# A change to a kernel

A Trainium2 kernel in raw Bass. Each change is traced through the code before it is run; then its result is given, and at the end why.

## The inputs

From the reference program:

~~~python
D_MODEL = 2048
BATCH = 1
SEQ = 256
DEPTH = 2
HEAD_DIM = 128
N_ATTN_HEADS = D_MODEL // (2 * HEAD_DIM)
N_CONV_GROUPS = D_MODEL // (2 * HEAD_DIM)
D_ATTN = N_ATTN_HEADS * HEAD_DIM
D_CONV = N_CONV_GROUPS * HEAD_DIM
D_MIX = D_ATTN + D_CONV
D_IN = 3 * D_ATTN + 3 * D_CONV
SPLIT_POINTS = (D_ATTN, 2 * D_ATTN, 3 * D_ATTN, 3 * D_ATTN + D_CONV, 3 * D_ATTN + 2 * D_CONV)
D_FF = 4 * D_MODEL
CONV_WIDTH = 3
DILATED_CONFIGS = ((128, 1), (512, 4), (2048, 16))
BAND_BLOCK = 128
ROPE_THETA = 10000.0
DEEPNORM_ALPHA = (2 * DEPTH) ** 0.25
DEEPNORM_BETA = (8 * DEPTH) ** -0.25
MOD_SCALE = 0.1
LN_EPS = 1e-5
RMS_EPS = 1e-6
NEG_INF = -1e30
kernel_name = "hymba_dilated_attn_shortconv_deepnorm_adaln"
_drawn_inputs = setup_inputs
def setup_inputs(seed: int = 0) -> dict:
    key = jax.random.key(seed)
    ks = jax.random.split(key, 16)
    f32 = jnp.float32
    col_scale = jnp.ones((D_IN,), f32).at[2 * D_ATTN:3 * D_ATTN].set(DEEPNORM_BETA)
    return {
        "x": jax.random.normal(ks[0], (BATCH, SEQ, D_MODEL), f32),
        "c": jax.random.normal(ks[1], (BATCH, D_MODEL), f32),
        "w_in": jax.random.normal(ks[2], (DEPTH, D_MODEL, D_IN), f32) * (D_MODEL ** -0.5) * col_scale,
        "conv_w": jax.random.normal(ks[3], (DEPTH, CONV_WIDTH, D_CONV), f32) * (CONV_WIDTH ** -0.5),
        "mix_norm_g": 1.0 + 0.02 * jax.random.normal(ks[4], (DEPTH, D_MIX), f32),
        "w_out": jax.random.normal(ks[5], (DEPTH, D_MIX, D_MODEL), f32) * (D_MIX ** -0.5) * DEEPNORM_BETA,
        "w_mod": jax.random.normal(ks[6], (DEPTH, D_MODEL, 6 * D_MODEL), f32) * (D_MODEL ** -0.5) * MOD_SCALE,
        "b_mod": 0.01 * jax.random.normal(ks[7], (DEPTH, 6 * D_MODEL), f32),
        "ln1_g": 1.0 + 0.02 * jax.random.normal(ks[8], (DEPTH, D_MODEL), f32),
        "ln1_b": 0.01 * jax.random.normal(ks[9], (DEPTH, D_MODEL), f32),
        "w_ff1": jax.random.normal(ks[10], (DEPTH, D_MODEL, D_FF), f32) * (D_MODEL ** -0.5) * DEEPNORM_BETA,
        "w_ff2": jax.random.normal(ks[11], (DEPTH, D_FF, D_MODEL), f32) * (D_FF ** -0.5) * DEEPNORM_BETA,
        "ln2_g": 1.0 + 0.02 * jax.random.normal(ks[12], (DEPTH, D_MODEL), f32),
        "ln2_b": 0.01 * jax.random.normal(ks[13], (DEPTH, D_MODEL), f32),
    }
def setup_inputs(seed=0):
    import zlib
    import numpy as np
    out = dict(_drawn_inputs(seed))
    spreads = {}
    factors = {'mix_norm_g': 5.493, 'ln1_b': 3.199, 'ln2_b': 3.284}
    for name, (base, spread) in spreads.items():
        noise = np.random.default_rng([zlib.crc32(name.encode()), seed]).standard_normal(out[name].shape)
        drawn = base * np.exp(spread * noise) if base else spread * noise
        out[name] = __import__('jax').numpy.asarray(drawn.astype(out[name].dtype))
    for name, factor in factors.items():
        out[name] = (out[name] * factor).astype(out[name].dtype)
    return out
~~~

## The kernel

This version passes the check below. Parts that the changes do not touch are left out, as marked.

~~~python
from contextlib import ExitStack
import numpy as np
import concourse.bass as bass
from concourse import mybir
F32 = mybir.dt.float32
F32R = mybir.dt.float32r
ALU = mybir.AluOpType
ACT = mybir.ActivationFunctionType
AX_X = mybir.AxisListType.X
P = 128
D = 2048
SEQ = 256
T = SEQ // P
DEPTH = 2
HEADS = 8
FF = 4 * D
LN_EPS, RMS_EPS, NEG_INF = 1e-5, 1e-6, -1e30
ALPHA = float((2 * DEPTH) ** 0.25)
SCALE = float(P) ** -0.5
KC = D // P
GK = 2
GROUPS = KC // GK
# ... lines 23 to 28 stand in the diff
BLOCKS = FF // D
U_LAYER = U_MIX + 2 * BLOCKS * (D // NCOL)
SLAB = 1024
SC = SLAB // P
# ... lines 33 to 39 stand in the diff
MOD_LAYER = MIX_SLABS + 8
HEAD_AT = [[20 + 24 * g + 2 * h for h in range(4)] for g in range(2)]
Q_AT = [10, 34]
K_AT = [18, 42]
O_AT = [35, 59]
Z_AT = [66, 90]
# ... lines 46 to 52 stand in the diff
    def add(name, count):
        nonlocal n
        at[name] = n
        n += count
    for layer in range(DEPTH):
        modded = layer < DEPTH - 1
        if layer == 0:
            add("start", START_SLABS)
        add(("fill", 2 * layer), 8)
        side = []
        for g in range(2):
            side += [(Q_AT[g], "q", 2, g), (K_AT[g], "k", 2, g), (O_AT[g], "o", 2, g)]
            side += [(HEAD_AT[g][h] + 3, "p", 1, 4 * g + h) for h in range(4)]
            side += [(Z_AT[g], "z", 2, g), (B_AT[g], "b", 2, g), (R_AT[g], "r", 2, g)]
        side += [(p, "red", 1, i) for i, p in enumerate(RED_AT)] + [(GATE_AT, "gate", 4, 0)]
        for _, name, count, i in sorted(side):
            add((name, layer, i), count)
        add(("red", layer, 5), 1)
        add(("fill", 2 * layer + 1), 8)
        add(("loop", layer), 3 * (8 + 2 * modded))
        add(("last h0", layer), 2)
        add(("last gate", layer), 4)
        add(("last h1", layer), 6)
        if modded:
            add(("last red", layer), 2)
    return at
def build(nc, x, cond_c, ln_cols, w_in, w_out, w_ff1, w_ff2, w_mod, b_mod, conv_w, mix_g, ln1_g, ln1_b,
          ln2_g, ln2_b, cos, sin, mask, ident, out):
    JOB = transpose_jobs()
    ctx = ExitStack()
    with ctx:
        def sb(name, shape, dt=F32):
# ... lines 85 to 91 stand in the diff
        u_lo = sb("u_lo", [P, KC, SEQ], F32R)
        m_hi = sb("m_hi", [P, KC, SEQ], F32R)
# ... lines 94 to 100 stand in the diff
        utmp = Z[:, 0:1024].rearrange("p (s n) -> p s n", s=2)
        hid = Z[:, 1024:2048].rearrange("p (t n) -> p t n", t=T)
        lngb = Z[:, 4096:8192].rearrange("p (s a n) -> p s a n", s=4, a=2)
        acc = Z[:, 4096:8192].rearrange("p (t n) -> p t n", t=T)
        S = Z[:, 0:768].rearrange("p (s n) -> p s n", s=2)
        PT = Z[:, 768:1536].rearrange("p (s n) -> p s n", s=2)
        rtmp = Z[:, 1536:2048]
# ... lines 108 to 123 left out
        mod_col = sb("mod_col", [P, SLABS * SC])
        mod_b = sb("mod_b", [P, SLABS * SC])
        mixg = sb("mixg", [P, DEPTH * KC])
        cw = sb("cw", [P, DEPTH * 3 * 8])
        cc_in = sb("cc_in", [P, KC])
        cc_e = sb("cc_e", [P, KC])
        cond = sb("cond", [P, KC])
        lnc = sb("lnc", [P, DEPTH * 4 * KC])
        u_scale = sb("u_scale", [P, KC])
        u_shift = sb("u_shift", [P, KC])
# ... lines 134 to 137 left out
        rst = sb("rst", [P, 8])
        nt = sb("nt", [P, 8])
        nmu = sb("nmu", [P, T])
        mx = sb("mx", [P, 2])
        nmx = sb("nmx", [P, 2, 2])
        rsum = sb("rsum", [P, 8])
        rinv = sb("rinv", [P, 8])
        ssq = sb("ssq", [P, 8])
        banks = [ctx.enter_context(nc.psum_tensor(f"bank{i}", [P, NCOL], F32)) for i in range(8)]
        pacc = [banks[0:2], banks[2:4]]
        tb = banks[4:6]
# ... lines 149 to 157 stand in the diff
        pair_used = sem("pair_used")
        mod_used = sem("mod_used")
        cond_exp = sem("cond_exp")
        cond_ready = sem("cond_ready")
        ones_ready = sem("ones_ready")
        acc_read = [sem(f"acc_read{i}") for i in range(2)]
        t_done = sem("t_done")
        t_read = [sem(f"t_read{i}") for i in range(2)]
        split_hi = sem("split_hi")
        split_ready = sem("split_ready")
        s_done = sem("s_done")
        s_read = sem("s_read")
        o_done = sem("o_done")
        o_read = sem("o_read")
        max_ready = sem("max_ready")
        exp_ready = sem("exp_ready")
        rope_ready = sem("rope_ready")
        rinv_ready = sem("rinv_ready")
        o_ready = sem("o_ready")
        var_ready = sem("var_ready")
        sd_ready = sem("sd_ready")
        sq_ready = sem("sq_ready")
# ... lines 180 to 185 stand in the diff
        act_step = sem("act_step")
        dve_step = sem("dve_step")
        stored = sem("stored")
        block = ctx.enter_context(nc.Block())
        def norm_index(fill):
            return 6 * ((fill - 1) // 2) + (4 if fill % 2 else 5)
        def at(b, per, const):
            return const if b is None else b * per + const
        def wait_job(eng, n):
            eng.wait_ge(t_done, n + 1)
        @block.sync
        def _(sp):
            small = [(idn[:], ident), (cs[:], cos), (sn[:], sin), (msk[:], mask), (mod_b[:], b_mod),
                     (mixg[:], mix_g), (cw[:], conv_w), (cc_in[:], cond_c), (lnc[:], ln_cols)]
            for dst, src in small:
                sp.dma_start(dst, src).then_inc(small_in, 16)
# ... lines 202 to 216 stand in the diff
                        load(w_in, (u + layer * U_IN) * GROUPS + j, u + base, j)
                with sp.Fori(0, U_OUT) as u:
                    for j in range(GROUPS):
                        load(w_out, (u + layer * U_OUT) * GROUPS + j, u + (base + U_IN), j)
                with sp.Fori(0, BLOCKS) as b:
                    for half, weights in enumerate((w_ff1, w_ff2)):
                        for u in range(4):
                            for j in range(GROUPS):
                                load(weights, (b * 4 + (layer * 4 * BLOCKS + u)) * GROUPS + j,
                                     b * 8 + (base + U_MIX + 4 * half + u), j)
            for s in range(4):
                sp.wait_ge(x_ready, 4 * (2 * DEPTH - 1) + s + 1)
                sp.dma_start(out.rearrange("(t p) n -> p t n", p=P)[:, :, s * NCOL:(s + 1) * NCOL],
                             xt[:, :, s * NCOL:(s + 1) * NCOL]).then_inc(stored, 16)
            sp.wait_ge(stored, 16 * 4)
        @block.gpsimd
        def _(pool):
            def chunk(row):
                return w_mod[bass.ds(row, 1), :, :].rearrange("a p n -> p a n")
            for k in range(8):
                pool.dma_start(start_raw[:, k:k + 1, :], chunk(k)).then_inc(start_in[k], 16)
            with pool.Fori(1, 2 * START_SLABS) as r:
                for k in range(8):
# ... lines 240 to 251 stand in the diff
            def sync(ins):
                ins.then_inc(act_step, 1)
# ... lines 254 to 263 stand in the diff
                wait_job(act, job)
                if affine is None:
                    act.wait_ge(split_ready, n - 1)
                    nc.scalar.activation(utmp[:, slot, :], tb[bank][:], ACT.Copy).then_inc(t_read[bank], 1)
                else:
                    if not (isinstance(n, int) and n < 2):
                        act.wait_ge(split_ready, n - 1)
                    for c in range(2):
                        scale, bias = affine(chunk + c)
                        ins = nc.scalar.activation(utmp[:, slot, c * SEQ:(c + 1) * SEQ],
                                                   tb[bank][:, c * SEQ:(c + 1) * SEQ], ACT.Identity,
                                                   bias=bias, scale=scale)
                    ins.then_inc(t_read[bank], 1)
            def split_high(read, slot, bank, dst, chunk):
                act.wait_ge(t_read[bank], read)
                nc.scalar.activation(dst[:, chunk:chunk + 2, :], utmp[:, slot, :], ACT.Copy).then_inc(split_hi, 1)
# ... lines 280 to 285 left out
            def load_gb(fill):
                g, b = (ln1_g, ln1_b) if fill % 2 else (ln2_g, ln2_b)
                layer = (fill - 1) // 2
                for s in range(4):
                    for a, src in enumerate((g, b)):
                        act.dma_start(lngb[:, s, a, :], src[layer:layer + 1, s * NCOL:(s + 1) * NCOL]
                                      .to_broadcast([P, NCOL])).then_inc(gb_in[s], 16)
# ... lines 293 to 302 stand in the diff
            def fill_unit(fill, unit, side):
                if fill:
                    deviation(norm_index(fill))
                    normalise(fill, 0)
                    normalise(fill, 1)
                if fill == 0:
                    act.wait_ge(norm_ready, 1)
                fill_job(fill, 0)
                fill_job(fill, 1)
                if fill:
                    normalise(fill, 2)
                fill_job(fill, 2)
                fill_job(fill, 3)
                for j in range(GROUPS):
                    ahead(unit, j)
                    if j == 0 and fill:
                        normalise(fill, 3)
# ... lines 320 to 323 left out
            def relu_square(b, u0):
                par = u0 % 2
                act.wait_ge(pair_used, at(b, 64, 8 * u0 + 8))
                for t in range(T):
                    ins = nc.scalar.activation(hid[:, t, :], pacc[par][t][:], ACT.Relu)
                ins.then_inc(acc_read[par], 1)
                act.wait_ge(acc_read[par], at(b, 4, u0 // 2 + 1))
                nc.scalar.activation(hid[:], hid[:], ACT.Square).then_inc(hid_ready, 1)
            def mixer(layer):
                base = U_LAYER * layer
                def side(u, j):
                    p = 8 * u + j
                    for g in range(2):
                        for name, at, dst in (("q", Q_AT[g], QT), ("k", K_AT[g], KT)):
                            if p == at:
                                for i in range(2):
                                    job = JOB[(name, layer, g)] + i
                                    wait_job(act, job)
                                    nc.scalar.activation(dst[:, 2 * i:2 * i + 2, :], tb[job % 2][:],
                                                         ACT.Copy).then_inc(t_read[job % 2], 1)
                        if p == 8 * (3 * g + 2) + 7:
                            act.wait_ge(pair_used, 8 * (base + u + 1))
                            for t in range(T):
                                ins = nc.scalar.activation(V[:, t, :], pacc[u % 2][t][:], ACT.Copy)
                            ins.then_inc(acc_read[u % 2], 1)
                        for h in range(4):
                            head = 8 * layer + 4 * g + h
                            start = HEAD_AT[g][h]
                            if p == start + 1:
                                act.wait_ge(max_ready, head + 1)
                                for t in range(T):
                                    sl = S[:, h % 2, t * P:(1 + 2 * t) * P]
                                    ins = nc.scalar.activation(sl, sl, ACT.Exp, bias=nmx[:, h % 2, t:t + 1],
                                                               accum_out=rsum[:, 4 * t + h:4 * t + h + 1])
                                ins.then_inc(exp_ready, 1)
                            if p == start + 3:
                                job = JOB[("p", layer, 4 * g + h)]
                                wait_job(act, job)
                                nc.scalar.activation(PT[:, h % 2, :], tb[job % 2][:, 0:3 * P],
                                                     ACT.Copy).then_inc(t_read[job % 2], 1)
                            if p == start + 5:
                                act.wait_ge(o_done, 10 * layer + 4 * g + h + 1)
                                act.wait_ge(rinv_ready, head + 1)
                                for t in range(T):
                                    nc.scalar.activation(junk[:, t, :], obank[:, t * P:(t + 1) * P], ACT.Square,
                                                         scale=rinv[:, 4 * t + h:4 * t + h + 1],
                                                         accum_out=ssq[:, 4 * t + h:4 * t + h + 1])
                                nc.scalar.activation(O[:, :, h * P:(h + 1) * P],
                                                     obank[:, 0:T * P].rearrange("p (t n) -> p t n", t=T),
                                                     ACT.Copy).then_inc(o_read, 1)
                        if p == HEAD_AT[g][3] + 6:
                            deviation(6 * layer + g)
                        if p == O_AT[g]:
                            for i in range(2):
                                job = JOB[("o", layer, g)] + i
                                n = SPLITS * layer + 8 + 2 * g + i
                                col = KC * layer
# ... lines 381 to 383 left out
                        if p == 8 * (3 * g + 6) + 7:
                            act.wait_ge(pair_used, 8 * (base + u + 1))
                            for t in range(T):
                                ins = nc.scalar.activation(A[:, t, :], pacc[u % 2][t][:], ACT.Copy)
                            ins.then_inc(acc_read[u % 2], 1)
                        if p == Z_AT[g]:
                            for i in range(2):
                                job = JOB[("z", layer, g)] + i
                                wait_job(act, job)
                                nc.scalar.activation(ZT[:, 2 * i:2 * i + 2, 2:2 + SEQ],
                                                     tb[job % 2][:].rearrange("p (c n) -> p c n", c=2),
                                                     ACT.Copy).then_inc(t_read[job % 2], 1)
                        if p == 8 * (3 * g + 8) + 7:
                            act.wait_ge(pair_used, 8 * (base + u + 1))
                            for t in range(T):
                                ins = nc.scalar.activation(B[:, t, :], pacc[u % 2][t][:], ACT.Copy)
                            ins.then_inc(acc_read[u % 2], 1)
                        if p == B_AT[g]:
# ... lines 402 to 407 left out
                        if p == R_AT[g]:
                            for i in range(2):
# ... lines 410 to 412 left out
                                nc.scalar.activation(m_hi[:, c:c + 2, :], Y[:, 2 * i:2 * i + 2, :],
                                                     ACT.Copy).then_inc(split_hi, 1)
                    if p == GATE_AT:
# ... lines 416 to 419 left out
                for u in range(U_MIX):
                    if u == 0:
                        fill_unit(2 * layer, base, lambda j: side(0, j))
                    else:
                        for j in range(GROUPS):
                            ahead(base + u, j)
                            side(u, j)
            def gate_rows(job0):
                for i in range(4):
                    job = job0 + i
                    wait_job(act, job)
                    nc.scalar.activation(gate[:, i * NCOL:(i + 1) * NCOL], tb[job % 2][:],
                                         ACT.Identity, bias=1.0).then_inc(t_read[job % 2], 1)
            def hidden(layer, b, s, block_no, job0):
                per = 8 + 2 * (layer < DEPTH - 1)
# ... lines 435 to 439 left out
            def mlp(layer):
                base = U_LAYER * layer + U_MIX
                def after_up(j):
                    if j == 7:
                        relu_square(None, base)
                        act.wait_ge(x_ready, 4 * (2 * layer + 1))
                        for t in range(T):
                            nc.scalar.activation(acc[:, t, :], zero[:].to_broadcast([P, D]),
                                                 ACT.Copy).then_inc(acc_zero, 1)
                fill_unit(2 * layer + 1, base, after_up)
                with act.Fori(0, BLOCKS - 1) as b:
                    for v in range(8):
                        for j in range(GROUPS):
                            ahead(b * 8 + (base + 1 + v), j)
                            if v < 4 and j == 2:
                                hidden(layer, b, v, 0, JOB[("loop", layer)] + LOOP_H[v])
# ... lines 456 to 458 left out
                final = layer == DEPTH - 1
                for v in range(7):
                    for j in range(GROUPS):
                        if not (final and v == 6 and j + AHEAD >= GROUPS):
# ... lines 463 to 475 left out
            nc.scalar.activation(cc_e[:], cc_in[:], ACT.Exp, scale=-1.0).then_inc(cond_exp, 1)
            nc.scalar.activation(nsn[:], sn[:], ACT.Copy, scale=-1.0).then_inc(cond_exp, 1)
            for j in range(AHEAD):
                prepare(0, j, first=True)
            for layer in range(DEPTH):
                mixer(layer)
                mlp(layer)
            fill = 2 * DEPTH
            deviation(norm_index(fill))
            for s in range(4):
                normalise(fill, s)
        @block.vector
        def _(dve):
            step = [0]
            def sync(ins):
                ins.then_inc(dve_step, 1)
                step[0] += 1
# ... lines 493 to 499 stand in the diff
            def mod_step(n, k, par, src, arrived, count):
                dve.wait_ge(arrived, count[1])
                a = mod_acc[:, par, :]
                if k == 0:
                    ins = nc.vector.tensor_scalar(a, src, cond[:, 0:1], None, ALU.mult)
                else:
                    dve.wait_ge(mod_used, count[0])
                    ins = nc.vector.scalar_tensor_tensor(out=a, in0=src, scalar=cond[:, k:k + 1], in1=a,
                                                         op0=ALU.mult, op1=ALU.add)
                ins.then_inc(mod_used, 1)
            def mod_next(q, loop=None):
# ... lines 511 to 520 stand in the diff
                    cols = slice(n * SC, (n + 1) * SC)
                    o, b = mod_col[:, cols], mod_b[:, cols]
                else:
                    o, b = mod_col[:, bass.ds(loop_n, SC)], mod_b[:, bass.ds(loop_n, SC)]
                nc.vector.tensor_tensor(o, tb[bank][:, 0:SC], b, ALU.add).then_inc(t_read[bank], 1)
            def split_low(n, src, hi, lo, chunk):
                dve.wait_ge(split_hi, n + 1)
                nc.vector.tensor_tensor(lo[:, chunk:chunk + 2, :], src, hi[:, chunk:chunk + 2, :].bitcast(F32),
                                        ALU.subtract).then_inc(split_ready, 1)
            def utmp_pair(slot):
                return utmp[:, slot, :].rearrange("p (c n) -> p c n", c=2)
# ... lines 532 to 534 left out
            def root(n, width):
                dve.wait_ge(sd_ready, n + 1)
                w = slice(0, width)
                sync(nc.vector.reciprocal(rst[:, w], sd[:, w]))
                sync(nc.vector.tensor_tensor(nt[:, w], rst[:, w], rst[:, w], ALU.mult))
                sync(nc.vector.scalar_tensor_tensor(out=nt[:, w], in0=nt[:, w], scalar=-0.5, in1=ve[:, w],
                                                    op0=ALU.mult, op1=ALU.mult))
                return nc.vector.scalar_tensor_tensor(out=rst[:, w], in0=nt[:, w], scalar=1.5, in1=rst[:, w],
                                                      op0=ALU.add, op1=ALU.mult)
            def statistics(fill, slab=None):
# ... lines 545 to 547 left out
                nc.vector.tensor_scalar(ve[:, 0:T], mv[:, :, 1], LN_EPS, None, ALU.add).then_inc(var_ready, 1)
# ... lines 549 to 551 left out
                if fill < 2 * DEPTH:
                    modulation(fill)
                sync(root(norm_index(fill), T))
                nc.vector.scalar_tensor_tensor(out=nmu[:], in0=mv[:, :, 0], scalar=-1.0, in1=rst[:, 0:T],
                                               op0=ALU.mult, op1=ALU.mult).then_inc(norm_ready, 1)
            def modulation(fill):
                shift = (6 * (fill // 2) + 3 * (fill % 2)) * KC
                sh, scale = mod_col[:, shift:shift + KC], mod_col[:, shift + KC:shift + 2 * KC]
                if fill == 0:
                    nc.vector.tensor_scalar(u_scale[:], scale, 1.0, None, ALU.add)
                    return nc.vector.tensor_copy(u_shift[:], sh)
                col = (4 * ((fill - 1) // 2) + 2 * ((fill - 1) % 2)) * KC
                g, b = lnc[:, col:col + KC], lnc[:, col + KC:col + 2 * KC]
                nc.vector.scalar_tensor_tensor(out=u_scale[:], in0=scale, scalar=1.0, in1=g, op0=ALU.add, op1=ALU.mult)
# ... lines 566 to 576 stand in the diff
                sync(ins)
                for t in range(T):
                    ins = nc.vector.tensor_tensor(xt[:, t, sl], xt[:, t, sl], lngb[:, s, 1, :], ALU.add)
                ins.then_inc(x_ready, 1)
# ... lines 581 to 586 stand in the diff
                    ahead(unit, j)
                    if j in (1, 4):
                        fill_low(fill, 4 if j == 1 else 6)
                        fill_low(fill, 5 if j == 1 else 7)
                    if fill and j in (2, 3, 5, 6):
                        gain(fill, (2, 3, 5, 6).index(j))
                    side(j)
            def residual(unit, par, s, alpha):
                dve.wait_ge(pair_used, 8 * unit + 8)
                sl = slice(s * NCOL, (s + 1) * NCOL)
                for t in range(T):
                    pr = pacc[par][t]
                    ins = nc.vector.tensor_tensor(pr[:], pr[:], gate[:, sl], ALU.mult)
                sync(ins)
                for t in range(T):
                    ins = nc.vector.scalar_tensor_tensor(out=xt[:, t, sl], in0=xt[:, t, sl], scalar=alpha,
                                                         in1=pacc[par][t][:], op0=ALU.mult, op1=ALU.add)
                ins.then_inc(acc_read[par], 1)
                dve.wait_ge(acc_read[par], unit // 2 + 1)
                for t in range(T):
                    ins = nc.vector.bn_stats(stats[:, t, s, :], xt[:, t, sl])
                sync(ins)
            def mixer(layer):
# ... lines 610 to 618 stand in the diff
                            job = JOB[("red", layer, i)]
                            reduced(n, job, job % 2)
                    for g in range(2):
                        for which in range(2):
                            if p == 8 * (3 * g + which) + 7:
                                rotate(u)
                        for h in range(4):
                            head = 8 * layer + 4 * g + h
                            start = HEAD_AT[g][h]
# ... lines 628 to 634 left out
                        if p == HEAD_AT[g][3] + 5:
                            dve.wait_ge(o_read, 8 * layer + 4 * g + 4)
                            nc.vector.tensor_scalar(ve[:], ssq[:], 1.0 / P, RMS_EPS, ALU.mult,
                                                    ALU.add).then_inc(var_ready, 1)
                        if p == HEAD_AT[g][3] + 6:
                            sync(root(6 * layer + g, 8))
                            sync(nc.vector.tensor_tensor(rst[:], rst[:], rinv[:], ALU.mult))
                            o8 = Z[:, 7176:8200].rearrange("p (i n) -> p i n", n=P)
                            nc.vector.tensor_tensor(o8, o8, rst[:].rearrange("p (i o) -> p i o", o=1).to_broadcast([P, 8, P]),
                                                    ALU.mult).then_inc(o_ready, 1)
                        if p == O_AT[g]:
# ... lines 646 to 648 left out
                        if p == 8 * (3 * g + 7) + 7:
                            dve.wait_ge(pair_used, 8 * (base + u + 1))
                            dve.wait_ge(acc_read[(u - 1) % 2], (base + u - 1) // 2 + 1)
                            for t in range(T):
                                ins = nc.vector.tensor_tensor(A[:, t, :], pacc[u % 2][t][:], A[:, t, :], ALU.mult)
                            ins.then_inc(acc_read[u % 2], 1)
                            sync(nc.vector.memset(ZT[:, :, 0:2], 0.0))
                        if p == Z_AT[g] + 1:
                            convolve(layer, g)
                        if p == B_AT[g]:
                            for i in range(2):
                                job = JOB[("b", layer, g)] + i
                                wait_job(dve, job)
                                nc.vector.tensor_tensor(Y[:, 2 * i:2 * i + 2, :],
                                                        tb[job % 2][:].rearrange("p (c n) -> p c n", c=2),
                                                        Y[:, 2 * i:2 * i + 2, :], ALU.mult).then_inc(t_read[job % 2], 1)
                        if p == SSQ_AT[g]:
                            dve.wait_ge(o_done, 10 * layer + 8 + g + 1)
                            nc.vector.tensor_scalar(ve[:], obank[:, 0:8], 1.0 / P, RMS_EPS, ALU.mult,
                                                    ALU.add).then_inc(var_ready, 1)
                            root(6 * layer + 2 + g, 8).then_inc(rms_ready, 1)
                        if p == R_AT[g]:
                            for i in range(2):
                                job = JOB[("r", layer, g)] + i
                                wait_job(dve, job)
                                for c in range(2):
                                    col = KC * layer + 8 + 4 * g + 2 * i + c
                                    yc = Y[:, 2 * i + c, :]
                                    ins = nc.vector.scalar_tensor_tensor(
                                        out=yc, in0=tb[job % 2][:, c * SEQ:(c + 1) * SEQ],
                                        scalar=mixg[:, col:col + 1], in1=yc, op0=ALU.mult, op1=ALU.mult)
# ... lines 680 to 689 left out
                def rotate(u):
                    dve.wait_ge(pair_used, 8 * (base + u + 1))
                    for t in range(T):
# ... lines 693 to 697 left out
                        for a in range(2):
                            nc.vector.tensor_tensor(o[:, :, a, :], ps[:, :, a, :], rows(cs), ALU.mult)
                        nc.vector.tensor_tensor(r[:, :, 0, :], ps[:, :, 1, :], rows(nsn), ALU.mult)
                        ins = nc.vector.tensor_tensor(r[:, :, 1, :], ps[:, :, 0, :], rows(sn), ALU.mult)
# ... lines 702 to 706 left out
                        ins = nc.vector.tensor_tensor(A[:, t, :], A[:, t, :], rtmp, ALU.add)
# ... lines 708 to 711 left out
                def scores(head, h):
                    s = S[:, h % 2, :]
                    dve.wait_ge(s_done, head + 1)
                    nc.vector.scalar_tensor_tensor(out=s, in0=sbank[:, 0:3 * P], scalar=SCALE, in1=msk[:],
                                                   op0=ALU.mult, op1=ALU.add).then_inc(s_read, 1)
# ... lines 717 to 719 left out
                    nc.vector.tensor_scalar(nmx[:, h % 2, :], mx[:], -1.0, None, ALU.mult).then_inc(max_ready, 1)
                def convolve(layer, g):
# ... lines 722 to 724 left out
                    for tap in range(3):
                        for c in range(4):
                            col = (layer * 3 + tap) * 8 + 4 * g + c
                            w, src = cw[:, col:col + 1], ZT[:, c, tap:tap + SEQ]
                            if tap == 0:
                                ins = nc.vector.tensor_scalar(Y[:, c, :], src, w, None, ALU.mult)
                            else:
                                ins = nc.vector.scalar_tensor_tensor(out=Y[:, c, :], in0=src, scalar=w,
                                                                     in1=Y[:, c, :], op0=ALU.mult, op1=ALU.add)
                        sync(ins)
                for u in range(U_MIX):
                    if u == 0:
                        slab = (START_SLABS + layer * MOD_LAYER - 1, JOB[("last red", layer - 1)] + 1) if layer else None
                        fill_unit(2 * layer, base, lambda j: side(0, j), slab)
                    else:
                        for j in range(GROUPS):
                            ahead(base + u, j)
                            side(u, j)
            def mlp(layer):
                base = U_LAYER * layer + U_MIX
                modded = layer < DEPTH - 1
                stride = 8 + 2 * modded
                q0 = (layer * MOD_LAYER + MIX_SLABS) * KC
                slab0 = START_SLABS + layer * MOD_LAYER + MIX_SLABS
                fill_unit(2 * layer + 1, base, lambda j: None,
                          (START_SLABS + layer * MOD_LAYER + 5, JOB[("red", layer, 5)]))
                loop0 = JOB[("loop", layer)]
                with dve.Fori(0, BLOCKS - 1) as b:
                    q = 0
                    for v in range(8):
                        unit = b * 8 + (base + 1 + v)
                        for j in range(GROUPS):
                            ahead(unit, j)
                            if modded and j in FF_MOD_AT:
                                mod_next(q0 + q, loop=b)
# ... lines 760 to 768 left out
                        if 3 <= v < 7:
                            par = (v + 1) % 2
                            s = v - 3
                            sl = slice(s * NCOL, (s + 1) * NCOL)
                            dve.wait_ge(pair_used, 8 * unit + 8)
                            if v == 3:
                                dve.wait_ge(acc_zero, T * (layer + 1))
                            for t in range(T):
                                ins = nc.vector.tensor_tensor(acc[:, t, sl], pacc[par][t][:], acc[:, t, sl], ALU.add)
                            ins.then_inc(acc_read[par], 1)
                last = base + 8 * (BLOCKS - 1) + 1
                final = layer == DEPTH - 1
                q = q0 + 32 * (BLOCKS - 1)
                for v in range(7):
                    for j in range(GROUPS):
                        if not (final and v == 6 and j + AHEAD >= GROUPS):
                            ahead(last + v, j)
                        if modded and (j in FF_MOD_AT or (v < 4 and j == 7)):
                            mod_next(q)
# ... lines 788 to 800 left out
            def fold(layer, s):
                job = JOB[("last gate", layer)] + s
                dve.wait_ge(t_read[job % 2], job // 2 + 1)
                sl = slice(s * NCOL, (s + 1) * NCOL)
                par = s % 2
                if s == 0:
                    u = U_LAYER * layer + U_MIX + 8 * (BLOCKS - 1)
                    dve.wait_ge(acc_read[(u - 1) % 2], (u - 1) // 2 + 1)
                for t in range(T):
                    ins = nc.vector.tensor_tensor(acc[:, t, sl], acc[:, t, sl], gate[:, sl], ALU.mult)
                sync(ins)
                for t in range(T):
                    ins = nc.vector.scalar_tensor_tensor(out=xt[:, t, sl], in0=xt[:, t, sl], scalar=ALPHA,
                                                         in1=acc[:, t, sl], op0=ALU.mult, op1=ALU.add)
# ... lines 815 to 820 left out
            sync(nc.vector.tensor_scalar(cc_e[:], cc_e[:], 1.0, None, ALU.add))
            sync(nc.vector.reciprocal(cc_e[:], cc_e[:]))
            nc.vector.tensor_tensor(cond[:], cc_in[:], cc_e[:], ALU.mult).then_inc(cond_ready, 1)
            dve.wait_ge(cond_ready, 1)
            for n in range(START_SLABS):
# ... lines 826 to 828 left out
                for k in range(KC):
                    q = n * KC + k
                    mod_step(n, k, n % 2, start_raw[:, q % 8, :], start_in[q % 8], (q, 16 * (q // 8 + 1)))
            for n in range(START_SLABS - 2, START_SLABS):
                job = JOB["start"] + n
                reduced(n, job, job % 2)
            for b in range(2):
                dve.wait_ge(t_read[b], START_SLABS // 2)
            modulation(0).then_inc(norm_ready, 1)
            for j in range(AHEAD):
                prepare(0, j)
            for layer in range(DEPTH):
# ... lines 841 to 847 stand in the diff
            def begin_job(job, bank=None, reads=None):
                bank = job % 2 if bank is None else bank
                if reads is None:
                    reads = job // 2
                    if reads < 1:
                        return tb[bank]
                pe.wait_ge(t_read[bank], reads)
                return tb[bank]
            def unit_groups(b, u0, hi, lo, operand=None, side=None):
                par = u0 % 2
                unit = at(b, 8, u0)
                for j in range(GROUPS):
                    if j == 0 and u0 >= 2:
                        pe.wait_ge(acc_read[par], at(b, 4, u0 // 2))
                    if operand is not None:
                        pe.wait_ge(split_ready, operand + (j + 1))
                    pe.wait_ge(lo_ready, 8 * unit + (j + 1))
                    for kk in range(GK):
                        k = GK * j + kk
                        wh = w_hi[:, j % AHEAD, kk * NCOL:(kk + 1) * NCOL]
                        wl = w_lo[:, j % AHEAD, kk * NCOL:(kk + 1) * NCOL]
                        for t in range(T):
                            o = pacc[par][t][:]
# ... lines 871 to 873 left out
                            ins = nc.tensor.matmul(o, hi[:, k, tok], wl, start=False, stop=(k == KC - 1))
# ... lines 875 to 877 left out
            def reduce_slab(par, job, bank=None, reads=None, steps=None):
                b = begin_job(job, bank, reads)
                pe.wait_ge(mod_used, steps)
                for c in range(SC):
                    ins = nc.tensor.matmul(b[:, c:c + 1], mod_acc[:, par, c * P:(c + 1) * P], ones[:, 0:1],
                                           start=True, stop=True)
                ins.then_inc(t_done, 1)
            def gate_rows(part, job0, after):
                pe.wait_ge(t_read[after % 2], after // 2 + 1)
                for i in range(4):
                    b = begin_job(job0 + i)
                    for c in range(4):
                        col = part * KC + 4 * i + c
                        ins = nc.tensor.matmul(b[:, c * P:(c + 1) * P], mod_col[:, col:col + 1].to_broadcast([P, P]),
                                               idn[:], start=True, stop=True)
                    ins.then_inc(t_done, 1)
            def turn(job, src, bank=None, reads=None):
                b = begin_job(job, bank, reads)
                for c in range(2):
                    for t in range(T):
                        ins = nc.tensor.transpose(b[:, c * SEQ + t * P:c * SEQ + (t + 1) * P], src(c, t), idn[:])
# ... lines 899 to 905 stand in the diff
                         lambda c, t: xt[:, t, (c0 + c) * P:(c0 + c + 1) * P])
            def fill_unit(fill, unit, side):
                fill_slice(fill, 0)
                fill_slice(fill, 1)
                def both(j):
                    if j in (1, 3):
                        fill_slice(fill, 2 if j == 1 else 3)
                    side(j)
                unit_groups(None, unit, u_hi, u_lo, operand=fill // 2 * SPLITS + fill % 2 * 16, side=both)
            def mixer(layer):
                base = U_LAYER * layer
                def side(u, j):
                    p = 8 * u + j
                    if p == GATE_AT:
                        gate_rows(6 * layer + 2, JOB[("gate", layer, 0)],
                                  JOB[("red", layer, 1)] if layer == 0 else JOB[("last red", layer - 1)] + 1)
                    for i, at in enumerate(RED_AT):
                        if p == at:
                            done = (START_SLABS + layer * MOD_LAYER + i + 1) * KC
                            reduce_slab(i % 2, JOB[("red", layer, i)], steps=done)
                    for g in range(2):
                        if p in (Q_AT[g], K_AT[g]):
                            name, which = ("q", 0) if p == Q_AT[g] else ("k", 1)
# ... lines 929 to 932 left out
                        for h in range(4):
                            head = 8 * layer + 4 * g + h
                            start = HEAD_AT[g][h]
# ... lines 936 to 968 left out
                        if p == O_AT[g]:
# ... lines 970 to 973 left out
                        if p == Z_AT[g]:
# ... lines 975 to 979 left out
                        if p == B_AT[g]:
# ... lines 981 to 997 left out
                        if p == R_AT[g]:
                            pe.wait_ge(rms_ready, 2 * layer + g + 1)
                            for i in range(2):
                                b = begin_job(JOB[("r", layer, g)] + i)
                                for c in range(2):
                                    for t in range(T):
                                        idx = 4 * t + 2 * i + c
                                        ins = nc.tensor.matmul(b[:, c * SEQ + t * P:c * SEQ + (t + 1) * P],
                                                               rst[:, idx:idx + 1].to_broadcast([P, P]), idn[:],
                                                               start=True, stop=True)
                                ins.then_inc(t_done, 1)
                for u in range(U_MIX):
# ... lines 1010 to 1016 left out
                reduce_slab(1, JOB[("red", layer, 5)],
                            steps=(START_SLABS + layer * MOD_LAYER + 6) * KC)
            def mlp(layer):
                base = U_LAYER * layer + U_MIX
                modded = layer < DEPTH - 1
                stride = 8 + 2 * modded
                steps0 = (START_SLABS + layer * MOD_LAYER + MIX_SLABS) * KC
# ... lines 1024 to 1031 left out
                loop0 = JOB[("loop", layer)]
                with pe.Fori(0, BLOCKS - 1) as b:
                    for v in range(8):
                        def side(j, v=v):
# ... lines 1036 to 1039 left out
                            if modded and (v, j) in ((4, 1), (7, 7)):
                                off = 8 + (v == 7)
                                reduce_slab(int(v == 7), b * stride + (loop0 + off), bank=(loop0 + off) % 2,
                                            reads=b * (stride // 2) + (loop0 + off) // 2,
                                            steps=b * 32 + (steps0 + KC * (1 + (v == 7))))
# ... lines 1045 to 1086 left out
def kernel(x, c, w_in, conv_w, mix_norm_g, w_out, w_mod, b_mod, ln1_g, ln1_b, w_ff1, w_ff2, ln2_g, ln2_b):
# ... lines 1088 to 1090 left out
    w_in = np.asarray(w_in)
    order = [0, 2, 4, 1, 3, 5, 8, 10, 6, 9, 11, 7]
    w_in = np.concatenate([w_in[:, :, s * NCOL:(s + 1) * NCOL] for s in order], axis=2)
# ... lines 1094 to 1098 left out
        "w_in": _groups(w_in),
# ... lines 1100 to 1120 left out
~~~

## The check

Each version is built for the chip and then run in the instruction-level simulator with its race detector on. The run must end, and the outputs must be finite and agree with the reference within bounds. A version can fail by a data race, a semaphore race, a deadlock, NaN or inf, wrong values, a read of memory that it has not written, or a refusal by the build. The simulator fills memory that was never written with NaN and refuses most reads of bytes that still belong to an earlier tile.

## Change 1, to the kernel above

~~~diff
--- before.py
+++ after.py
@@ -23,6 +23,8 @@
 NCOL = 512
 GW = GK * NCOL
 AHEAD = 4
+RAW = 4
+MODS = 4
 U_IN = (6 * D // 2) // NCOL
 U_OUT = D // NCOL
 U_MIX = U_IN + U_OUT
@@ -33,7 +35,7 @@
 SLABS = DEPTH * 6 * D // SLAB
 START_SLABS = 2 * D // SLAB
 MIX_SLABS = 6
-MIX_MOD_AT = (0, 1, 2, 4, 5, 6)
+MIX_MOD_AT = [8 * u + j for u in range(1, 16) for j in range(7) if j != 3 or u >= 9]
 FF_MOD_AT = (1, 3, 4, 6)
 SPLITS = 56
 LOOP_H = (0, 2, 4, 6)
@@ -46,7 +48,7 @@
 B_AT = [72, 96]
 SSQ_AT = [74, 98]
 R_AT = [76, 100]
-RED_AT = [22, 43, 65, 86, 107]
+RED_AT = [MIX_MOD_AT[KC * (i + 1) - 1] + 2 for i in range(MIX_SLABS - 1)]
 GATE_AT = 54
 def transpose_jobs():
     at, n = {}, 0
@@ -85,7 +87,7 @@
             return ctx.enter_context(nc.sbuf_tensor(name, shape, dt))
         def sem(name):
             return ctx.enter_context(nc.semaphore(name))
-        raw = sb("raw", [P, GROUPS, GW])
+        raw = sb("raw", [P, RAW, GW])
         w_hi = sb("w_hi", [P, AHEAD, GW], F32R)
         w_lo = sb("w_lo", [P, AHEAD, GW], F32R)
         u_hi = sb("u_hi", [P, KC, SEQ], F32R)
@@ -94,7 +96,7 @@
         m_lo = sb("m_lo", [P, KC, SEQ], F32R)
         xt = sb("xt", [P, T, D])
         gate = sb("gate", [P, D])
-        mod_raw = sb("mod_raw", [P, 2, SLAB])
+        mod_raw = sb("mod_raw", [P, MODS, SLAB])
         mod_acc = sb("mod_acc", [P, 2, SLAB])
         Z = sb("Z", [P, 8200])
         start_raw = Z[:, 0:8 * SLAB].rearrange("p (s n) -> p s n", n=SLAB)
@@ -149,9 +151,9 @@
         sbank, obank = banks[6], banks[7]
         small_in = sem("small_in")
         x_in = sem("x_in")
-        raw_in = [sem(f"raw_in{j}") for j in range(GROUPS)]
+        raw_in = [sem(f"raw_in{j}") for j in range(RAW)]
         start_in = [sem(f"start_in{j}") for j in range(8)]
-        mod_in = [sem(f"mod_in{j}") for j in range(2)]
+        mod_in = [sem(f"mod_in{j}") for j in range(MODS)]
         gb_in = [sem(f"gb_in{j}") for j in range(4)]
         hi_ready = sem("hi_ready")
         lo_ready = sem("lo_ready")
@@ -180,6 +182,7 @@
         rms_ready = sem("rms_ready")
         norm_ready = sem("norm_ready")
         xhat_ready = sem("xhat_ready")
+        xhat1_ready = sem("xhat1_ready")
         x_ready = sem("x_ready")
         hid_ready = sem("hid_ready")
         acc_zero = sem("acc_zero")
@@ -202,15 +205,16 @@
             sp.dma_start(xt[:], x.rearrange("(t p) n -> p t n", p=P)).then_inc(x_in, 16)
             sp.wait_ge(mod_used, 44)
             def load(weights, row, unit, j, free=True):
+                slot = j % RAW
                 if free:
-                    sp.wait_ge(lo_ready, 8 * (unit - 1) + j + 1)
-                sp.dma_start(raw[:, j:j + 1, :],
-                             weights[bass.ds(row, 1), :, :].rearrange("a p n -> p a n")).then_inc(raw_in[j], 16)
+                    sp.wait_ge(lo_ready, 8 * unit + (j - RAW + 1))
+                sp.dma_start(raw[:, slot:slot + 1, :],
+                             weights[bass.ds(row, 1), :, :].rearrange("a p n -> p a n")).then_inc(raw_in[slot], 16)
             for layer in range(DEPTH):
                 base = U_LAYER * layer
                 if layer == 0:
                     for j in range(GROUPS):
-                        load(w_in, j, 0, j, free=False)
+                        load(w_in, j, 0, j, free=j >= RAW)
                 first = 1 if layer == 0 else 0
                 with sp.Fori(first, U_IN) as u:
                     for j in range(GROUPS):
@@ -240,12 +244,12 @@
                     pool.wait_ge(mod_used, 8 * r + (k - 7))
                     pool.dma_start(start_raw[:, k:k + 1, :], chunk(r * 8 + k)).then_inc(start_in[k], 16)
             first = START_SLABS * KC
-            for k in range(2):
+            for k in range(MODS):
                 pool.dma_start(mod_raw[:, k:k + 1, :], chunk(first + k)).then_inc(mod_in[k], 16)
-            with pool.Fori(1, (SLABS - START_SLABS) * KC // 2) as r:
-                for k in range(2):
-                    pool.wait_ge(mod_used, 2 * r + (first + k - 1))
-                    pool.dma_start(mod_raw[:, k:k + 1, :], chunk(r * 2 + (first + k))).then_inc(mod_in[k], 16)
+            with pool.Fori(1, (SLABS - START_SLABS) * KC // MODS) as r:
+                for k in range(MODS):
+                    pool.wait_ge(mod_used, MODS * r + (first + k - MODS + 1))
+                    pool.dma_start(mod_raw[:, k:k + 1, :], chunk(r * MODS + (first + k))).then_inc(mod_in[k], 16)
         @block.scalar
         def _(act):
             step = [0]
@@ -254,10 +258,10 @@
                 step[0] += 1
                 act.wait_ge(act_step, step[0])
             def prepare(unit, j, first=False):
-                act.wait_ge(raw_in[j], 16 * (unit + 1))
+                act.wait_ge(raw_in[j % RAW], unit * (16 * GROUPS // RAW) + 16 * (j // RAW + 1))
                 if not first:
                     act.wait_ge(pair_used, 8 * unit + (j - AHEAD + 1))
-                nc.scalar.activation(w_hi[:, j % AHEAD, :], raw[:, j, :], ACT.Copy).then_inc(hi_ready, 1)
+                nc.scalar.activation(w_hi[:, j % AHEAD, :], raw[:, j % RAW, :], ACT.Copy).then_inc(hi_ready, 1)
             def ahead(unit, j):
                 prepare(unit + (j + AHEAD) // GROUPS, (j + AHEAD) % GROUPS)
             def split(n, slot, job, bank, dst, chunk, affine=None):
@@ -293,10 +297,8 @@
             def normalise(fill, s):
                 if s == 0:
                     act.wait_ge(norm_ready, fill + 1)
-                for t in range(T):
-                    sl = xt[:, t, s * NCOL:(s + 1) * NCOL]
-                    nc.scalar.activation(sl, sl, ACT.Identity, bias=nmu[:, t:t + 1],
-                                         scale=rst[:, t:t + 1]).then_inc(xhat_ready, 1)
+                sl = xt[:, 0, s * NCOL:(s + 1) * NCOL]
+                nc.scalar.activation(sl, sl, ACT.Identity, bias=nmu[:, 0:1], scale=rst[:, 0:1]).then_inc(xhat_ready, 1)
             def deviation(n):
                 act.wait_ge(var_ready, n + 1)
                 nc.scalar.activation(sd[:], ve[:], ACT.Sqrt).then_inc(sd_ready, 1)
@@ -493,7 +495,7 @@
                 dve.wait_ge(dve_step, step[0])
             def prepare(unit, j):
                 dve.wait_ge(hi_ready, 8 * unit + (j + 1))
-                nc.vector.tensor_tensor(w_lo[:, j % AHEAD, :], raw[:, j, :], w_hi[:, j % AHEAD, :].bitcast(F32),
+                nc.vector.tensor_tensor(w_lo[:, j % AHEAD, :], raw[:, j % RAW, :], w_hi[:, j % AHEAD, :].bitcast(F32),
                                         ALU.subtract).then_inc(lo_ready, 1)
             def ahead(unit, j):
                 prepare(unit + (j + AHEAD) // GROUPS, (j + AHEAD) % GROUPS)
@@ -511,10 +513,10 @@
                 k, par = q % KC, q // KC % 2
                 first = START_SLABS * KC
                 if loop is None:
-                    count = (first + q, 16 * (q // 2 + 1))
+                    count = (first + q, 16 * (q // MODS + 1))
                 else:
-                    count = (loop * 32 + (first + q), loop * 256 + 16 * (q // 2 + 1))
-                mod_step(None, k, par, mod_raw[:, q % 2, :], mod_in[q % 2], count)
+                    count = (loop * 32 + (first + q), loop * (16 * 32 // MODS) + 16 * (q // MODS + 1))
+                mod_step(None, k, par, mod_raw[:, q % MODS, :], mod_in[q % MODS], count)
             def reduced(n, job, bank, loop_n=None):
                 wait_job(dve, job)
                 if loop_n is None:
@@ -566,11 +568,15 @@
                 sync(nc.vector.scalar_tensor_tensor(out=u_shift[:], in0=scale, scalar=1.0, in1=b,
                                                     op0=ALU.add, op1=ALU.mult))
                 sync(nc.vector.tensor_tensor(u_shift[:], u_shift[:], sh, ALU.add))
+            def normalise(s):
+                sl = xt[:, 1, s * NCOL:(s + 1) * NCOL]
+                nc.vector.tensor_scalar(sl, sl, rst[:, 1:2], nmu[:, 1:2], ALU.mult, ALU.add).then_inc(xhat1_ready, 1)
             def gain(fill, s):
                 dve.wait_ge(gb_in[s], 32 * fill)
                 if fill < 2 * DEPTH:
                     wait_job(dve, JOB[("fill", fill)] + 2 * s + 1)
-                dve.wait_ge(xhat_ready, 8 * (fill - 1) + 2 * (s + 1))
+                dve.wait_ge(xhat_ready, 4 * (fill - 1) + s + 1)
+                dve.wait_ge(xhat1_ready, 4 * (fill - 1) + s + 1)
                 sl = slice(s * NCOL, (s + 1) * NCOL)
                 for t in range(T):
                     ins = nc.vector.tensor_tensor(xt[:, t, sl], xt[:, t, sl], lngb[:, s, 0, :], ALU.mult)
@@ -581,6 +587,9 @@
             def fill_unit(fill, unit, side, slab=None):
                 if fill:
                     statistics(fill, slab)
+                    dve.wait_ge(norm_ready, fill + 1)
+                    for s in range(4):
+                        normalise(s)
                 for i in range(4):
                     fill_low(fill, i)
                 for j in range(GROUPS):
@@ -610,9 +619,8 @@
                 base = U_LAYER * layer
                 def side(u, j):
                     p = 8 * u + j
-                    if j in MIX_MOD_AT:
-                        q = 6 * u + MIX_MOD_AT.index(j)
-                        mod_next(q + (layer * MOD_LAYER * KC))
+                    if p in MIX_MOD_AT:
+                        mod_next(MIX_MOD_AT.index(p) + layer * MOD_LAYER * KC)
                     for i, at in enumerate(RED_AT):
                         if p == at:
                             n = START_SLABS + layer * MOD_LAYER + i
@@ -841,7 +849,9 @@
                 mixer(layer)
                 mlp(layer)
             statistics(2 * DEPTH)
+            dve.wait_ge(norm_ready, 2 * DEPTH + 1)
             for s in range(4):
+                normalise(s)
                 gain(2 * DEPTH, s)
         @block.tensor
         def _(pe):
@@ -899,7 +909,8 @@
                 ins.then_inc(t_done, 1)
             def fill_slice(fill, s):
                 if fill:
-                    pe.wait_ge(xhat_ready, 8 * (fill - 1) + 2 * (s + 1))
+                    pe.wait_ge(xhat_ready, 4 * (fill - 1) + s + 1)
+                    pe.wait_ge(xhat1_ready, 4 * (fill - 1) + s + 1)
                 for i in range(2):
                     c0 = 4 * s + 2 * i
                     turn(JOB[("fill", fill)] + 2 * s + i,
~~~

### Trace

1. Hunks in order.
- Constants: `RAW = 4`, `MODS = 4`.
- `MIX_MOD_AT` becomes a list of positions p = 8u+j, and `RED_AT` is derived from it. These set the DVE modulation steps, the reduction positions and the job numbers from `transpose_jobs`.
- `raw` shrinks from 8 to 4 slots and `mod_raw` grows from 2 to 4. `raw_in` and `mod_in` get 4 semaphores each, and `xhat1_ready` is new.
- SP `load`, Pool's `mod_raw` loop, ACT and DVE `prepare`, and `mod_next` get new slots and counts.
- Normalising is split: ACT handles t=0 (`xhat_ready`), DVE handles t=1 (`xhat1_ready`). `gain`, `fill_unit`, the tail and PE `fill_slice` follow.

2. Weight ring. Load (unit, j) overwrites group 8·unit+j−4, whose low half raises `lo_ready` to 8·unit+j−3. The line `sp.wait_ge(lo_ready, 8 * unit + (j - RAW + 1))` waits for that value. At unit 0, j=4 waits for 1, and `free=j >= RAW` leaves 0..3 free. DVE's `lo_ready` follows its wait on `hi_ready`, so both readers are covered. The arrival wait is 32·unit + 16·(j//4+1): unit 0 j=7 gives 32, and unit 1 j=0 gives 48, the third load of slot 0. Each slot has one DMA in flight. This closes.

3. Space: `raw` falls by 4·1024·4 = 16 KiB per partition and `mod_raw` rises by 2·1024·4 = 8 KiB. The total shrinks.

4. `mod_raw` ring. Load q into slot q%4 replaces q−4, done at 64+q−3. Pool waits `MODS * r + (first + k - MODS + 1)` = 4r+k+61, which is the same. There are 20·16 = 320 rows, so r runs to 79 and the last row is 4·79+64+3 = 383. In the loop, 32 steps per trip give 8 loads per slot, or 128, matching `loop * (16 * 32 // MODS)`. The ring closes if exactly the planned number of steps is taken.

5. Steps taken. For u=1..8, j runs over 0,1,2,4,5,6: 48 positions. For u=9..15, j runs over 0..6: 49. That is 97 positions, while six slabs of 16 need 96. The old list gave 6·16 = 96. `U_MIX` is 12+4 = 16, so u=15 exists and p=126 runs index 96. In layer 0 this is `mod_next(96)`, and the MLP loop starts at `q0` = 6·16 = 96 and repeats it. After the extra step `mod_used` is 161, which lets Pool load q=100 into slot 0 (4·25+61 = 161) before the second read of q=96. That is an unordered write against a read. In layer 1 the index is 96+224 = 320, which waits for `mod_in[0]` ≥ 16·81 while only 80 loads exist. This fault is real and lies at p=126 or later.

6. Reduction positions. Index 15 is u=3, j=4: p=28, so 30. Index 31 is u=6, j=1: 49, so 51. Index 47 is the last of u=8: 70, so 72. Index 63 is u=11, j=1: 89, so 91. Index 79 is u=13, j=3: 107, so 109. Each follows its slab's last step. Is the accumulator free for reuse? Index 32 (slab 2, parity 0) is at p=50, after DVE's `reduced` at 30. Index 48 (parity 1) is at p=72, after 51. These close.

7. Does any reduction position coincide with another job? Yes: 72 is `B_AT[0]`, and 51 is `HEAD_AT[1][2] + 3`. The old values 22, 43, 65, 86, 107 coincided with none. `sorted(side)` breaks a tie by name, so "b" precedes "red" and "p" precedes "red". In PE's `side`, the loop `for i, at in enumerate(RED_AT)` stands before `for g in range(2)`, where `if p == B_AT[g]` stands. PE therefore meets red first at p=72, though its number is higher.

8. Job numbers in layer 0: start 0–3, fill 4–11, q 12–13, k 14–15, p 16–19, red(30) 20, q 21–22, o 23–24, k 25–26, p(47,49,51) 27–29, red(51) 30, p(53) 31, gate 32–35, o 36–37, z 38–39, b 40–41, red(72) 42.

9. PE at p=72 calls `reduce_slab(i % 2, JOB[("red", layer, i)], steps=done)`. The job is 42, bank 0, so `begin_job` waits for `t_read[0]` ≥ 42//2 = 21. The even jobs below 42 are 0, 2, ..., 40, which is 21 jobs. The 21st read is that of b job 40, whose transposes belong to the `B_AT` branch behind the blocked wait on the same queue. The body of that branch is left out, but its guard places it later.

10. Can another increment supply the 21st read? DVE at p=72 also meets red first: `reduced` does `wait_job(dve, 42)`, needing `t_done` ≥ 43, with at most 40 jobs done. DVE stops there, so its own read of job 40 (`job = JOB[("b", layer, g)] + i`) is behind it. ACT has no other bank-0 job that PE has issued. PE and DVE wait on each other for ever.

11. The tie at 51. Red is job 30, bank 0, and needs 15 reads: even jobs 0..28 supply them, so it does not block. PE's place for head transposes is left out. If it is p=51, red raises `t_done` to 30 first and ACT's `wait_job(29)` passes before job 29 is written: an unordered PSUM read of `tb[1]`. If it is p=50, the order holds. The printed lines do not decide this.

12. Normalising. DVE waits for `norm_ready` ≥ fill+1 after `statistics`, then writes t=1, raising `xhat1_ready` four times per fill. PE and `gain` wait for both at 4(fill−1)+s+1. The `tensor_scalar` with two fp32 [P,1] scalars of one dtype is legal: the Trainium skill (VectorE: DVE Perf Modes) requires two such scalars to share a dtype. `nmu` and `rst` are waited for through `norm_ready`. This closes, and it lies after the stall anyway.

13. Ranking. The stall at p=72 of layer 0 follows from printed lines on every schedule and precedes the 97th step at p=126. A race at p=51 could be met earlier, but it depends on an unseen line. The forecast is a deadlock: PE waits for a bank-0 read of a job it has not issued.

Verdict before the run: it deadlocks (chance of passing: 2 in 100).

### Result

The version failed with a data race.

~~~text
PsumBankConflict: PSUM bank conflict (core 0): Activation READ(bank5) and the earlier PE WRITE(bank5) both use PSUM bank 5, partitions 0-31, and nothing orders them: the earlier instruction is PE instruction #799 and engine Activation is only synchronized with PE instructions through #796.
Prior Instruction I-9047 :  PE Matmult out=[dt.float32@bank5_set+256:[[512, 128], [1, 128]]] in=[dt.float32@idn_set:[[128, 128], [1, 128]], dt.float32@Z_set+256:[[8200, 128], [1, 128]]] start_tensor_calc=True stop_tensor_calc=True is_transpose=True tile_size=(128, 128) tile_position=(0, 0)  update:S[t_done]++1
Current Instruction I-1859 : ACT Activation wait:S[t_done]>=30 out=[dt.float32@Z_set+768:[[8200, 128], [1, 384]]] in=[dt.float32@bank5_set:[[512, 128], [1, 384]], 0, 1, 0] func=ActivationFunctionType.Copy  update:S[t_read1]++1
~~~

## Trying a fix

Step 11 found this: at p=51, job 30's reduction lifts `t_done` to 30, so ACT's `S[t_done]>=30` passes, with ACT only synchronized through PE #796, while transpose #799 still writes job 29 in bank5. Reductions need free positions; 52 precedes `GATE_AT`. Steps 9 and 5 need 73 and 96 entries.

~~~diff
--- before.py
+++ after.py
@@ -36,5 +36,5 @@
 START_SLABS = 2 * D // SLAB
 MIX_SLABS = 6
-MIX_MOD_AT = [8 * u + j for u in range(1, 16) for j in range(7) if j != 3 or u >= 9]
+MIX_MOD_AT = [8 * u + j for u in range(1, 16) for j in range(7) if j != 3 or u >= 9][:MIX_SLABS * KC]
 FF_MOD_AT = (1, 3, 4, 6)
 SPLITS = 56
@@ -49,5 +49,5 @@
 SSQ_AT = [74, 98]
 R_AT = [76, 100]
-RED_AT = [MIX_MOD_AT[KC * (i + 1) - 1] + 2 for i in range(MIX_SLABS - 1)]
+RED_AT = [MIX_MOD_AT[KC * (i + 1) - 1] + (3 if i in (1, 2) else 2) for i in range(MIX_SLABS - 1)]
 GATE_AT = 54
 def transpose_jobs():
~~~

The reductions now stand at 30, 52, 73, 91 and 109, none of which is a position of another transpose job, so issue order and job number agree. Job 30 is still read before the gate rows at 54. The slice leaves 96 steps, matching `q0` and the last reduction's count. Rings and totals are unchanged. The remaining risk is an unseen head or normalising line that the early stop hid; the printed waits there close. Chance of passing: 86 in 100.

The patched version passed the check.

The check found no race, stall or wrong value in the simulator; the patched version was not run on a chip. The patch cures the fault, because issue order matches job number again, and it gives up no part of the change. PE's place for the head transposes stands in left-out lines, so the match there rests on the message, which shows job 29 issued after the reduction, and on the pass. No run tested the move to 73 or the slice to 96 steps alone. The offset 3 is chosen by hand, so new positions in `HEAD_AT` or `B_AT` would need the comparison again.

## Why change 1 failed

The rule comes from the code: `t_done` is a bare count, and `wait_job` asks only for job number plus one, so jobs must be issued in number order. `sorted(side)` gives a tie to "p" or "b" before "red", while PE runs its `RED_AT` loop first. The old positions 22, 43, 65, 86 and 107 met no other job.

A run on a chip could go wrong as well: nothing stops ACT from reading before the transposes land. The Trainium skill (PSUM) says that a TensorE write meeting a ScalarE read in one bank and quadrant raises `PSUM_COLLISION`, and that the colliding read mostly gets wrong data.

The trace in hindsight. Step 11 found the exact failure, then left it open: "The printed lines do not decide this." Step 13 ranked the stall at p=72 above it.

For every other name in `side`, a printed PE guard uses the same position (`Q_AT`, `K_AT`, `O_AT`, `Z_AT`, `B_AT`, `R_AT`, `GATE_AT`, `RED_AT`). That made `HEAD_AT[g][h] + 3` the likely PE place for "p", and 51 comes before 72. Position 50 was given equal weight without that comparison.

Steps 9 and 10 follow from the code, but that stall was never run, as the race stopped the first run; the patched version moves 72 to 73 and does not have it. Step 5's 97th position is also real but was not run; the slice `[:MIX_SLABS * KC]` removes it.

To carry over. When positions that number jobs on a shared counting semaphore are recomputed, list every coincidence and compare the sort's tie order with the issuing engine's branch order. Judge the earliest coincidence first, using the other jobs' guards to place an unseen one.
